# A change to a kernel

A Trainium2 kernel in Tile. Each change is traced through the code before it is run; then its result is given, and at the end why.

## The inputs

From the reference program:

~~~python
D_MODEL = 1024
BATCH = 1
SEQ = 128
DEPTH = 1
DEC_BATCH = 1
DEC_SEQ = 2048
PAST_LEN = 128
GRID_W = 64
D_MIX = D_MODEL
D_CONV = D_MIX // 2
D_MLSTM = D_MIX - D_CONV
N_HEADS = 4
HEAD_DIM = D_MLSTM // N_HEADS
N_GATES = 4 * N_HEADS
D_IN = 3 * D_CONV + 4 * D_MLSTM + N_GATES
D_FF = ((8 * D_MODEL // 3 + 127) // 128) * 128
CHUNK = 128
EPS = 1e-6
kernel_name = 'hymba_conv_mlstm_diffusion_step'
_drawn_inputs = setup_inputs
def setup_inputs(seed: int = 0) -> dict:
    key = jax.random.key(seed)
    ks = jax.random.split(key, 24)
    nrm = lambda k, shape, scale: scale * jax.random.normal(k, shape, jnp.float32)
    forget_bias = jnp.linspace(3.0, 6.0, N_HEADS)
    gate_offset = jnp.zeros((4, N_HEADS), jnp.float32).at[1].set(forget_bias).at[3].set(forget_bias)
    return {
        'x_prompt': nrm(ks[0], (BATCH, SEQ, D_MODEL), 1.0),
        'x_sample': nrm(ks[1], (DEC_BATCH, DEC_SEQ, D_MODEL), 1.0),
        'state_C': nrm(ks[2], (DEC_BATCH, DEPTH, 2, N_HEADS, HEAD_DIM, HEAD_DIM), 0.5),
        'state_n': nrm(ks[3], (DEC_BATCH, DEPTH, 2, N_HEADS, HEAD_DIM), 0.5),
        'state_m': nrm(ks[4], (DEC_BATCH, DEPTH, 2, N_HEADS), 1.0),
        'c': nrm(ks[5], (DEC_BATCH, D_MODEL), 1.0),
        'c_ctx': nrm(ks[6], (D_MODEL,), 1.0),
        'w_mod': nrm(ks[7], (DEPTH, D_MODEL, 6 * D_MODEL), D_MODEL ** -0.5),
        'b_mod': nrm(ks[8], (DEPTH, 6 * D_MODEL), 0.02),
        'norm1': 1.0 + nrm(ks[9], (DEPTH, D_MODEL), 0.02),
        'w_in': nrm(ks[10], (DEPTH, D_MODEL, D_IN), D_MODEL ** -0.5),
        'b_gate': gate_offset + nrm(ks[11], (DEPTH, 4, N_HEADS), 0.1),
        'conv_sc_w': nrm(ks[12], (DEPTH, 3, D_CONV), 3 ** -0.5),
        'conv_sc_b': nrm(ks[13], (DEPTH, D_CONV), 0.02),
        'mh_norm': 1.0 + nrm(ks[14], (DEPTH, D_MLSTM), 0.02),
        'w_out': nrm(ks[15], (DEPTH, D_MIX, D_MODEL), D_MIX ** -0.5),
        'norm2': 1.0 + nrm(ks[16], (DEPTH, D_MODEL), 0.02),
        'w_up': nrm(ks[17], (DEPTH, D_MODEL, 2 * D_FF), D_MODEL ** -0.5),
        'conv_ffn_w': nrm(ks[18], (DEPTH, 3, 2 * D_FF), 3 ** -0.5),
        'conv_ffn_b': nrm(ks[19], (DEPTH, 2 * D_FF), 0.02),
        'w_down': nrm(ks[20], (DEPTH, D_FF, D_MODEL), D_FF ** -0.5),
        'final_norm': 1.0 + nrm(ks[21], (D_MODEL,), 0.02),
    }
def setup_inputs(seed=0):
    import zlib
    import numpy as np
    out = dict(_drawn_inputs(seed))
    spreads = {}
    factors = {'state_C': 8.0,
     'state_n': 8.0,
     'state_m': 8.0,
     'conv_sc_b': 6.361,
     'mh_norm': 8.0,
     'norm2': 5.013,
     'conv_ffn_b': 6.142,
     'final_norm': 2.752}
    for name, (base, spread) in spreads.items():
        noise = np.random.default_rng([zlib.crc32(name.encode()), seed]).standard_normal(out[name].shape)
        drawn = base * np.exp(spread * noise) if base else spread * noise
        out[name] = __import__('jax').numpy.asarray(drawn.astype(out[name].dtype))
    for name, factor in factors.items():
        out[name] = (out[name] * factor).astype(out[name].dtype)
    return out
~~~

## The kernel

This version passes the check below. Parts that the changes do not touch are left out, as marked.

~~~python
from contextlib import ExitStack
from itertools import chain, count, islice
import numpy as np
import concourse.bass as bass
import concourse.tile as tile
from concourse import mybir
from concourse._compat import with_exitstack
F32 = mybir.dt.float32
F32R = mybir.dt.float32r
AF = mybir.ActivationFunctionType
ALU = mybir.AluOpType
AX = mybir.AxisListType
PSUM = bass.MemoryType.PSUM
DRAM = bass.MemoryType.DRAM
P = 128
D = 1024
KT = 8
NCH = 17
T = NCH * P
NL = 16
H = 4
# ... lines 22 to 24 left out
NB = 272
EPS = 1e-6
QS = 128 ** -0.5
NEG = -1.0e30
WN = 1056
BL = [(i, min(384, T - i)) for i in range(0, T, 384)]
NU = 1088
HALF = ((0, 288, 2), (1152, 512, 1))
SW = 2304
BA = (0, 1, 2)
BB = (3, 4, 5)
def bc(ap, shape):
    return ap.to_broadcast(shape)
def chunks(b):
    t0, n = BL[b]
    return range(t0 // P, (t0 + n) // P)
def spans(t0, t1):
    return [(a, b, v) for a, b, v in ((t0, min(t1, P), 0), (max(t0, P), t1, 1)) if a < b]
@with_exitstack
def hymba_kernel(ctx: ExitStack, tc: tile.TileContext, I, O):
    nc = tc.nc
    V, S, G, PE, Q = nc.vector, nc.scalar, nc.gpsimd, nc.tensor, nc.sync
    dr = ctx.enter_context(tc.tile_pool(name="dr", bufs=1, space=DRAM))
    cst = ctx.enter_context(tc.tile_pool(name="cst", bufs=1))
    pst = ctx.enter_context(tc.tile_pool(name="pst", bufs=1, space=PSUM))
    kD = dr.tile([H, P, T], F32, name="kD")
    qD = dr.tile([H, P, T], F32, name="qD")
    oD = dr.tile([H, P, T], F32, name="oD")
# ... lines 53 to 73 left out
    modT = cst.tile([P, 48, 2], F32, name="modT")
    ab = cst.tile([P, 2, KT, 2], F32, name="ab")
# ... lines 76 to 80 left out
    def run(g, side=None, every=1):
        for i, _ in enumerate(g):
            if side and i % every == 0:
                next(side, None)
    pin = tc.keep_in_program_order
    def in_order(first):
        behind = {}
        for i in nc.cur_bb.bb.instructions[first:]:
            if i.engine in behind:
                tc.add_manual_dep(i, behind[i.engine].name, mybir.DependencyInfo(
# ... lines 91 to 96 left out
    def load_w(src, n=1024):
        return split_w(get_w(src, n), n)
    def split_w(st, n=1024):
        wh = wp.tile([P, WN], F32R, name="wh")
        S.activation(wh[:, :n], st[:, :n], AF.Copy)
# ... lines 102 to 105 left out
    def affine(n, k0, k1):
        s0 = 8 if n == 0 else 32
        V.scalar_tensor_tensor(ab[:, n, k0:k1], modT[:, s0 + k0:s0 + k1, :], 1.0,
                               bc(nrm[:, n, k0:k1, None], [P, k1 - k0, 2]), op0=ALU.add, op1=ALU.mult)
    def inv_rms(ss, n, r):
# ... lines 111 to 115 left out
        for i0, i1, w in ((0, n // P, P), (n // P, nch, n % P)):
            if i0 < i1 and w:
                V.tensor_scalar(r[:w, i0:i1], ps[:w, i0:i1], 1.0 / D, EPS, op0=ALU.mult, op1=ALU.add)
                G.tensor_tensor(r[:w, i0:i1], r[:w, i0:i1], mhalf[:w, i0:i1], op=ALU.pow)
    def spread(r, n):
        ps = pst.tile([P, 512], F32, name="st")
        for i in range((n + P - 1) // P):
            w = min(P, n - i * P)
            PE.matmul(ps[:, i * P:i * P + w], bc(r[:w, i:i + 1], [w, P]), ident[:w, :w], start=True, stop=True)
        return ps
    def load_x(b, src, pool, name, bufs):
        t0, n = BL[b]
        xt = []
        for kh in range(2):
            x = pool.tile([P, 4, 384], F32, name=name, bufs=bufs)
            Q.dma_start(x[:, :, :n], src[4 * kh:4 * kh + 4, :, t0:t0 + n].rearrange("k p t -> p k t"))
            xt.append(x)
        return xt
    def rcol(b):
        t0, n = BL[b]
        return rc[:, t0 // P:(t0 + n) // P]
    def squares(b, xt):
        n = BL[b][1]
        ss = ssp.tile([P, 384], F32, name="ss")
        for k in range(KT):
            x = xt[k // 4][:, k % 4, :n]
# ... lines 142 to 148 left out
    def apply(b, xt, norm):
        t0, n = BL[b]
        rb = spread(rcol(b), n)
        hH, hL = h_pair()
        sh = 0 if norm == 0 else 24
        for k in range(KT):
            x = xt[k // 4][:, k % 4]
            for a, e, v in spans(t0, t0 + n):
                a, e = a - t0, e - t0
                V.scalar_tensor_tensor(x[:, a:e], x[:, a:e], ab[:, norm, k, v:v + 1], rb[:, a:e],
                                       op0=ALU.mult, op1=ALU.mult)
                sv = modT[:, sh + k, v:v + 1]
                if k % 2 == 0:
                    S.activation(hH[:, k, a:e], x[:, a:e], AF.Identity, bias=sv)
                    V.scalar_tensor_tensor(hL[:, k, a:e], x[:, a:e], sv, hH[:, k, a:e].bitcast(F32),
                                           op0=ALU.add, op1=ALU.subtract)
                else:
                    S.activation(x[:, a:e], x[:, a:e], AF.Identity, bias=sv)
                    S.activation(hH[:, k, a:e], x[:, a:e], AF.Copy)
                    G.tensor_sub(hL[:, k, a:e], x[:, a:e], hH[:, k, a:e].bitcast(F32))
        return hH, hL
    def h_pair():
        pool = hps[next(turn) % 3]
        return [pool.tile([P, KT, 384], F32R, name=n) for n in ("hH", "hL")]
    def make_h(b, src, norm):
        return apply(b, load_x(b, src, xp, "xt", 2), norm)
    def acc_tile():
        return pas[next(accs) % len(pas)].tile([P, 512], F32, name="acc")
    def gemm(w, h, n):
        (wh, wl), (hH, hL) = w, h
        acc = acc_tile()
        for k in range(KT):
# ... lines 181 to 183 left out
            PE.matmul(acc[:, :n], w_l, hH[:, k, :n], start=False, stop=(k == KT - 1))
        return acc
    ORDER = (6, 0, 1, 5, 2, 4, 3)
    def pieces(hf, q):
        t0, nb, _ = HALF[hf]
        if hf == 0:
            return (t0 + 2 * nb * q, t0 + 2 * nb * q + nb), nb, lambda kk: ((4 * q + kk) * nb, (4 * q + kk + 1) * nb)
        w = nb // 2
        return (t0 + w * q, t0 + w * q + nb), w, lambda kk: (kk * nb + q * w, kk * nb + (q + 1) * w)
    def sums(hf, pool, qs=range(2), direct=()):
        for q in qs:
            ts, w, cols_of = pieces(hf, q)
            nb = HALF[hf][1]
            h0, o = (ts[0], 0) if hf == 0 else (HALF[hf][0], ts[0] - HALF[hf][0])
            rb = pool.tile([P, 576], F32, name="rb", bufs=1)
            for i, s in enumerate(ts):
                ps = pst.tile([P, 512], F32, name="st")
                for c in range(s // P, (s + w - 1) // P + 1):
                    a, e = max(s, c * P), min(s + w, (c + 1) * P)
                    PE.matmul(ps[:, a - s:e - s], bc(rc[:, c:c + 1], [P, P]), ident[:, a - c * P:e - c * P],
                              start=True, stop=True)
                S.activation(rb[:, i * w:(i + 1) * w], ps[:, :w], AF.Copy)
            def load(kk):
                f = pool.tile([P, SW], F32, name="F", bufs=2)
                for i, k in ((4, kk + 4), (6, kk)):
# ... lines 209 to 227 stand in the diff
                G.tensor_sub(f[:, 2], f[:, 5], f[:, 7])
                V.tensor_sub(f[:, 3], f[:, 4], f[:, 1])
                c0, c1 = cols_of(kk)
                for i in direct:
# ... lines 232 to 242 stand in the diff
    def split(hf, i):
        put_f(get_f(hf, i), hf, i)
    def get_f(hf, i, parts=range(2)):
        f = fpool.tile([P, SW], F32, name="F", bufs=2)
        w = 2 * HALF[hf][1] * HALF[hf][2]
        o, n = parts[0] * w, len(parts) * w
        Q.dma_start(f[:, :n], tDs[hf][i, :, o:o + n])
        return f
    def put_f(f, hf, i, parts=range(2)):
        w = 2 * HALF[hf][1] * HALF[hf][2]
        o = parts[0] * w
        th, tl = slots[i]
        for p in parts:
            q = slice(p * w, (p + 1) * w)
            x = f[:, p * w - o:(p + 1) * w - o]
            S.activation(th[:, q], x, AF.Copy)
            V.tensor_sub(tl[:, q], x, th[:, q].bitcast(F32))
    def get_up(j):
        st = fp.tile([P, 2, 1024], F32, name="st", bufs=2)
        for m in range(2):
            Q.dma_start(st[:, m], I["w_up"][m * FT + j])
        return st
    def weights(st):
        a11, a12, a21, a22 = (st[:, m, k:k + 512] for m in range(2) for k in (0, 512))
        s = fp.tile([P, 512], F32, name="s", bufs=1)
        def part(a, on_pool):
            wh = fp.tile([P, 512], F32R, name="wh", bufs=3)
            wl = fp.tile([P, 512], F32R, name="wl", bufs=3)
            S.activation(wh, a, AF.Copy)
# ... lines 272 to 280 left out
    def stages(st):
        for hf in range(2):
            for j in range(FT):
                for i, w in enumerate(weights(st if hf + j == 0 else get_up(j))):
# ... lines 285 to 287 left out
    with ExitStack() as ph1:
        wp = ph1.enter_context(tc.tile_pool(name="wp", bufs=4))
        xp = ph1.enter_context(tc.tile_pool(name="xp", bufs=2))
        pas = [ph1.enter_context(tc.tile_pool(name="pa", bufs=2, space=PSUM))]
        sqp = ph1.enter_context(tc.tile_pool(name="sqp", bufs=2))
        rp = ph1.enter_context(tc.tile_pool(name="rp", bufs=6))
# ... lines 294 to 296 left out
        rq = ph0.enter_context(tc.tile_pool(name="rq", bufs=2))
        phr = ExitStack()
        gp = phr.enter_context(tc.tile_pool(name="gp", bufs=1, side="right"))
        php = ExitStack()
        pas.append(php.enter_context(tc.tile_pool(name="pa1", bufs=2, space=PSUM)))
# ... lines 302 to 307 left out
        def load_vg(j):
            return [load_w(I["w_vg"][j, kk], WN) for kk in range(2)]
        def vg(blocks, hs, ws):
            for b in blocks:
                hH, hL = hs[b]
                for j in range(2):
                    for c in chunks(b):
                        o = c * P - BL[b][0]
                        acc = acc_tile()
                        for k in range(KT):
                            w_h, w_l = (x[:, (k % 4) * 264:(k % 4 + 1) * 264] for x in ws[2 * j + k // 4])
                            a_h, a_l = hH[:, k, o:o + P], hL[:, k, o:o + P]
# ... lines 320 to 326 stand in the diff
                        V.tensor_add(gates[:, c, j * 8:(j + 1) * 8], acc[:, 256:264],
                                     bgate[:, j * 8:(j + 1) * 8])
                        yield
        def head(w, b, h, hs, dst, func, scale):
            t0, n = BL[b]
            acc = gemm(w, hs[b], n)
            r = rp.tile([P, 384], F32, name="row")
            S.activation(r[:, :n], acc[:, :n], func, scale=scale)
            if func == AF.Sigmoid:
                S.activation(r[:, :n], r[:, :n], AF.Copy, scale=mhn[:, h:h + 1])
            Q.dma_start(dst[h][:, t0:t0 + n], r[:, :n])
        def heads(blocks, hs, w0, dst, func, scale, by_block=False):
            if by_block:
                ws = [load_w(I["w_in"][w0 + h]) for h in range(H)]
                for b in blocks:
                    for h in range(H):
                        head(ws[h], b, h, hs, dst, func, scale)
                        yield
                return
            for h in range(H):
                w = load_w(I["w_in"][w0 + h])
# ... lines 348 to 357 stand in the diff
                    Q.dma_start(yD[m][:, t0:t0 + n], yr[:, :n])
                stores.clear()
            def get():
                for src in islice(todo, 1):
                    got.append(get_w(src))
            def split():
                if got:
                    ws.append(split_w(got.pop(0)))
            for m in range(4):
                wc, wx, wb = ws[:3]
                del ws[:3]
# ... lines 369 to 376 stand in the diff
                    if j < 2:
# ... lines 378 to 384 stand in the diff
                    S.activation(yr[:, :n], cr[:, :n], AF.Identity, bias=scw[:, m, 3:4], scale=scw[:, m, 1:2])
                    for s0, s1, v in spans(t0, t0 + n):
                        w = GW if v else P
                        uu = cr[:, s0 - t0:s1 - t0].rearrange("p (r w) -> p r w", w=w)
                        yy = yr[:, s0 - t0:s1 - t0].rearrange("p (r w) -> p r w", w=w)
                        V.scalar_tensor_tensor(yy[:, :, 1:], uu[:, :, :w - 1], scw[:, m, 0:1],
                                               yy[:, :, 1:], op0=ALU.mult, op1=ALU.add)
                        V.scalar_tensor_tensor(yy[:, :, :w - 1], uu[:, :, 1:], scw[:, m, 2:3],
# ... lines 393 to 401 stand in the diff
                    if j == 0:
# ... lines 403 to 410 stand in the diff
            r = rc[:, BL[grp[0]][0] // P:sum(BL[grp[-1]]) // P]
            ps = pst.tile([P, 512], F32, name="st")
            cols = [(ss, o) for b, ss in zip(grp, sss) for o in range(0, BL[b][1], P)]
            for i, (ss, o) in enumerate(cols):
                PE.matmul(ps[:, i:i + 1], ss[:, o:o + P], ones[:, 0:1], start=True, stop=True)
# ... lines 416 to 458 stand in the diff
                    _, m, b = steps[k]
                    t0, n = BL[b]
                    xr = rp.tile([P, 384], F32, name="row")
                    Q.dma_start(xr[:, :n], I["x"][m][:, t0:t0 + n])
                    rows.append(xr)
            def close(b, m, xr):
                t0, n = BL[b]
                Q.dma_start(xD[m][:, t0:t0 + n], xr[:, :n])
                if m == 0:
                    second = b in grps[1]
                    sq = sss[b] = (rq if second else ssp).tile([P, 384], F32, name="cr" if second else "ss")
                else:
                    sq = sqp.tile([P, 384], F32, name="sq")
                S.activation(sq[:, :n], xr[:, :n], AF.Square)
                return b, m, sq
            def add(b, m, sq):
# ... lines 475 to 489 stand in the diff
                if len(behind) > 1:
                    squared.append(close(*behind.pop(0)))
                if k + 4 < len(steps):
                    if k % 4 < 2:
                        got.append(get_w(I["w_out"][steps[k - k % 4 + 4 + k % 4][1]]))
# ... lines 495 to 521 stand in the diff
            def mod_pe(mt):
                st = stp.tile([P, 1024], F32, name="wm", bufs=5)
                Q.dma_start(st, I["w_mod"][mt])
                ps = acc_tile()
                for k in range(KT):
                    PE.matmul(ps[:, :P], st[:, k * P:(k + 1) * P], bc(csil[:, k, None, :], [P, 64, 2]),
                              start=(k == 0), stop=(k == KT - 1))
                V.tensor_scalar(modT[:, mt, :], ps[:, :2], bmod[:, mt:mt + 1], None, op0=ALU.add)
            def mods(k0, k1):
# ... lines 531 to 534 left out
            Q.dma_start(bmod, I["b_mod"])
            mod_pe(8)
            Q.dma_start(nrm, I["norms"])
            mod_pe(0)
            affine(0, 0, 1)
            Q.dma_start(ident, I["ident"])
            mods(1, 2)
            xs = {3: load_x(3, I["x"], xp, "xt", 2)}
            ss = squares(3, xs[3])
            mods(2, 4)
            ws = load_vg(0)
            inv_rms(ss, 384, rcol(3))
            mods(4, 8)
            hs[3] = apply(3, xs[3], 0)
            ws += load_vg(1)
            Q.dma_start(bgate, I["b_gate"].to_broadcast([P, 16]))
            cB = stp.tile([P, 2, 1024], F32, name="cB")
            def late():
                Q.dma_start(scw, I["conv_sc_w"])
                Q.dma_start(mhn, I["mh_norm"])
                Q.dma_start(maskN, I["maskN"])
                Q.dma_start(fw, I["conv_ffn"])
                Q.dma_start(cB.rearrange("p v f -> p (v f)"), I["cr"].to_broadcast([P, 2048]))
                S.activation(cB, cB, AF.Silu)
            def mod_dve():
                for mt in range(16, 48):
                    st = stp.tile([P, 1024], F32, name="wm", bufs=5)
                    Q.dma_start(st, I["w_modr"][mt - 16])
                    t = stp.tile([P, 2], F32, name="mt", bufs=2)
                    for v in range(2):
                        jk = pm.tile([P, 2, 512], F32, name="y")
                        V.scalar_tensor_tensor(jk.rearrange("p a b -> p (a b)"), st, 1.0, cB[:, v], op0=ALU.mult, op1=ALU.mult,
                                               accum_out=t[:, v:v + 1])
                    V.tensor_scalar(modT[:, mt, :], t, bmod[:, mt:mt + 1], None, op0=ALU.add)
                    if mt == 39:
                        affine(1, 0, KT)
                    yield
            def prep(b):
                xs[b] = load_x(b, I["x"], stp, "xs", 4)
                ss = squares(b, xs[b])
                yield
                inv_rms(ss, BL[b][1], rcol(b))
                yield
                hs[b] = apply(b, xs[b], 0)
                yield
            def first_stats(mod):
                for b in BA:
                    ss = squares(b, load_x(b, I["x"], xp, "xt", 2))
                    yield
                    yield from islice(mod, 3)
                    inv_rms(ss, BL[b][1], rcol(b))
                    yield
            def down_sums():
                n = KH * P // 2
                todo = [(m, q) for m in range(4) for q in range(2)]
                def load(m, q):
                    t = []
                    for mm, oo in ((m + 4, (n * 2, 0)), (m, (0, n * 2))):
                        x = stp.tile([P, 4, 384], F32, name="xs", bufs=4).rearrange("p a b -> p (a b)")
                        for i, o in enumerate(oo):
                            y = x[:, i * n:(i + 1) * n]
                            pin(Q.dma_start(y, I["w_down"][mm][:, o + q * n:o + (q + 1) * n]))
                            t.append(y)
                    return t
                t = load(*todo[0])
                yield
                for k, (m, q) in enumerate(todo):
                    nt = load(*todo[k + 1]) if k < 7 else None
# ... lines 603 to 610 left out
                    for i, x in enumerate((a22, a11, a21, a12)):
                        Q.dma_start(wsD[i, m][:, q * n:(q + 1) * n], x)
                    t = nt
            late()
            mod = mod_dve()
            side = chain(first_stats(mod), mod, down_sums())
            run(vg((3,), hs, ws), prep(4))
            run(vg((4,), hs, ws), prep(5))
            run(vg((5,), hs, ws))
            run(heads(BB, hs, 16, kD, AF.Copy, 1.0), side)
            run(heads(BB, hs, 12, qD, AF.Copy, QS), side)
            run(shortconv(BB, hs), side)
            go = heads(BB, hs, 20, oD, AF.Sigmoid, 1.0, by_block=True)
            for b in BA:
                run(islice(go, 4), side)
                hs[b] = make_h(b, I["x"], 0)
            run(side)
        ml = phr.enter_context(tc.tile_pool(name="ml", bufs=1, side="right"))
        WG, EM, AC = range(3)
        def row_scans(ls, ir, groups, m_in, dst):
            b = gt.tile([P, P], F32, name="rb")
# ... lines 632 to 666 left out
        def gate_phase():
# ... lines 668 to 683 left out
                ps = pm.tile([P, 512], F32, name="S")
# ... lines 685 to 690 left out
                ps = pm.tile([P, 512], F32, name="S")
# ... lines 692 to 707 left out
                ps = pm.tile([P, 512], F32, name="S")
# ... lines 709 to 713 left out
            o, dec, _ = yield from row_scans(ls, ir, [(0, 64), (64, 128)], lat_m, nD[H:])
            yield
            cols = ml.tile([P, 3, P], F32, name="cols")
            ps = pm.tile([P, 512], F32, name="S")
# ... lines 718 to 720 left out
            ps = pm.tile([P, 512], F32, name="S")
            PE.matmul(ps[:, :P], bc(dec[:, 0:1], [P, P]), ident, start=True, stop=True)
            decB = ml.tile([P, P], F32, name="decB")
# ... lines 724 to 732 left out
                ps = pm.tile([P, 512], F32, name="S")
# ... lines 734 to 738 left out
            o2, _, nl2 = yield from row_scans(ls2, ir2, [(0, 4), (32, 36)], ctx_m, nD[:H])
# ... lines 740 to 748 left out
            return cols, colc, decB
# ... lines 750 to 752 left out
        def load2(pool, name, src, c, hp, bufs=3):
# ... lines 754 to 760 left out
        class Sums:
            def __init__(self, c, hp):
                self.c, self.hp = c, hp
            def load(self):
                self.k2, self.v2 = load2(ml, "k2", kD, self.c + 1, self.hp), load_v(self.c + 1, self.hp)
            def first(self):
                c, hp = self.c, self.hp
                wg = colsel(colc if c < 0 else cols, WG, max(c, 0), hp)
                ps = pm.tile([P, 512], F32, name="S")
# ... lines 770 to 772 left out
                S.activation(self.kT, ps[:, :256], AF.Copy)
                self.vw = ms.tile([P, 2, 2, 129], F32, name="vw", bufs=3)
                V.tensor_tensor(self.vw, bc(self.v2[:, :, None, :], [P, 2, 2, 129]),
                                bc(wg[:, :, :, None], [P, 2, 2, 129]), op=ALU.mult)
            def second(self):
# ... lines 778 to 782 left out
                if c < 0:
                    so = ml.tile([P, 2, 2, 129], F32, name="sb", bufs=4)
                    S.activation(so.rearrange("p h d n -> p h (d n)"), pk[:, :, :258], AF.Copy)
                    Q.dma_start(O["s"][:, 2 * hp:2 * hp + 2], so)
                    return
                sb = sbs[hp]
                S.activation(sb[:, :, 0, :], pk[:, :, :129], AF.Copy)
                if c:
                    nsb = ml.tile([P, 2, 2, 129], F32, name="sb", bufs=4)
                    for h in range(2):
                        r = 64 + c * 4 + 2 * hp + h
                        V.scalar_tensor_tensor(nsb[:, h, 1, :], sb[:, h, 1, :], decB[:, r:r + 1],
                                               pk[:, h, 129:258], op0=ALU.mult, op1=ALU.add)
                    sbs[hp] = nsb
                Q.dma_start(sD[hp, c], sb)
        class Mix:
            def __init__(self, c, hp):
                self.c, self.hp = c, hp
                self.cols = colc if c < 0 else cols
            def load(self):
                c, hp = self.c, self.hp
                self.k2, self.v2 = load2(ml, "k2", kD, c + 1, hp), load_v(c + 1, hp)
                self.q2 = load2(mb, "q2", qD, c + 1, hp)
                if c >= 0:
                    self.sb = ml.tile([P, 2, 2, 129], F32, name="sb", bufs=4)
                    Q.dma_start(self.sb, sD[hp, c])
            def rows(self):
# ... lines 810 to 814 left out
            def mask(self):
                W = self.R[:, :, 0]
                G.tensor_add(W, W, bc(maskN[:, None], [P, 2, 2, P]))
            def exps(self):
                c, hp, W = self.c, self.hp, self.R[:, :, 0]
                acol = colsel(self.cols, AC, max(c, 0), hp)
                for h in range(2):
                    for d in range(2):
                        S.activation(W[:, h, d], W[:, h, d], AF.Exp, bias=acol[:, h, d:d + 1])
            def scores(self):
                self.psS = pm.tile([P, 512], F32, name="S")
                for h in range(2):
                    PE.matmul(self.psS[:, h * P:(h + 1) * P], self.k2[:, h], self.q2[:, h], start=True, stop=True)
            def queries(self):
                if self.c >= 0:
                    Z = self.R[:, :, 1]
                    V.tensor_tensor(Z, Z, bc(self.q2[:, :, None, :], [P, 2, 2, P]), op=ALU.mult)
            def weigh(self):
                W = self.R[:, :, 0]
                V.tensor_tensor(W, bc(self.psS[:, :256].rearrange("p (h t) -> p h t", h=2)[:, :, None, :],
                                      [P, 2, 2, P]), W, op=ALU.mult)
            def out(self):
                c, sf = self.c, sfs[self.hp]
                self.y = y = pm.tile([P, 2, 512], F32, name="y", bufs=2)
                for h in range(2):
                    for d in range(2):
                        o = y[:, h, d * 129:(d + 1) * 129]
                        if c >= 0:
                            PE.matmul(o, self.R[:, h, 1, d], sf[:, h] if d == 0 else self.sb[:, h, 1],
# ... lines 844 to 855 stand in the diff
                V.scalar_tensor_tensor(den, yv[:, :, :, 128], -1.0, den, op0=ALU.mult, op1=ALU.max)
                V.reciprocal(den, den)
            def heads(self):
                yv, den = self.yv, self.den
                hv = self.hv = mb.tile([P, 2, P], F32, name="hv", bufs=4)
                ss = self.ss = mb.tile([P, 2], F32, name="hss", bufs=2)
                sj = mb.tile([P, P], F32, name="sj", bufs=2)
                for h in range(2):
                    S.activation(hv[:, h], yv[:, h, 0, :P], AF.Copy, scale=den[:, h, 0:1])
                for h in range(2):
                    V.scalar_tensor_tensor(hv[:, h], yv[:, h, 1, :P], den[:, h, 1:2], hv[:, h],
# ... lines 867 to 872 stand in the diff
                G.tensor_tensor(ss, ss, mhalf[:, :2], op=ALU.pow)
            def scale(self):
                for h in range(2):
                    S.activation(self.hv[:, h], self.hv[:, h], AF.Copy, scale=self.ss[:, h:h + 1])
            def gate(self):
                self.o2 = load2(mb, "o2", oD, self.c + 1, self.hp, 5)
            def turn(self):
                self.psT = pst.tile([P, 512], F32, name="st")
                for h in range(2):
                    PE.transpose(self.psT[:, h * P:(h + 1) * P], self.hv[:, h], ident)
            def third(self):
                o2 = self.o2
                V.tensor_tensor(o2, self.psT[:, :256].rearrange("p (h t) -> p h t", h=2), o2, op=ALU.mult)
            def last(self):
                hp, t0 = self.hp, (self.c + 1) * P
                Q.dma_start(yD[4 + 2 * hp:6 + 2 * hp, :, t0:t0 + P].rearrange("h d t -> d h t"), self.o2)
                if hp:
                    done.add(self.c + 1)
        def weave(units, fill, rate, stages):
            n = len(units)
            for i in range(-max(k for k, _ in stages), n + 4):
# ... lines 894 to 896 left out
                if -1 <= i < n + 3:
                    for _ in range(int((i + 2) * rate) - int((i + 1) * rate)):
                        next(fill, None)
        run(vg(BA, hs, load_vg(0) + load_vg(1)))
        with tc.tile_pool(name="gt", bufs=1, side="right") as gt:
            gph = gate_phase()
            kh = heads(BA, hs, 16, kD, AF.Copy, 1.0)
            while True:
                try:
                    next(gph)
                except StopIteration as e:
                    cols, colc, decB = e.value
                    break
                next(kh, None)
                next(kh, None)
            run(kh)
        php.close()
        del pas[1]
        pm = phr.enter_context(tc.tile_pool(name="pm1", bufs=1, space=PSUM))
        sbs, sfs = [], []
        for hp in range(2):
            sb = ml.tile([P, 2, 2, 129], F32, name="sb", bufs=4)
            Q.dma_start(sb[:, :, 1, :], I["state"][:, 1, 2 * hp:2 * hp + 2, :])
            sbs.append(sb)
            sf = ml.tile([P, 2, 129], F32, name=f"sf{hp}")
            Q.dma_start(sf, I["state"][:, 0, 2 * hp:2 * hp + 2, :])
# ... lines 923 to 960 stand in the diff
    cur = {}
    def load_u(x, g, p, c, j, half):
        a, e = CK[c]
        t0 = (2 * g + p) * PN + half * NB
        x = x[:, :(e - a) * NB]
        Q.dma_start(x.rearrange("p (j t) -> p j t", t=NB),
                    uD[j * KH + a:j * KH + e, :, t0:t0 + NB].rearrange("j p t -> p j t"))
        return x
    def first_forms():
        for cs_ in (((0, 0), (0, 1)), ((0, 2), (1, 0))):
            f, o = fpool.tile([P, SW], F32, name="F", bufs=2), 0
# ... lines 972 to 975 left out
    with ph2:
# ... lines 977 to 979 left out
        slots.update({i: slot(i, "left") for i in ORDER[2:]})
        def conv(hf, j, ra, rg):
            n, r0 = NU, hf * GW
            t2 = up.tile([P, 2, NU], F32, name="tt", bufs=1)
            def tap(o, i, w):
                V.scalar_tensor_tensor(o, i, w, o, op0=ALU.mult, op1=ALU.add)
            for h, raw in ((0, ra), (1, rg)):
# ... lines 987 to 989 left out
                S.activation(t[:, :n], raw[:, r0:r0 + n], AF.Identity, bias=bb, scale=w1)
# ... lines 991 to 1007 left out
        side = sums(1, fpool)
        cv = iter(())
        while ahead:
            nxt = next(prods, None)
            if nxt:
                ahead.append(nxt)
            hf, j, i, (wh, wl) = ahead.pop(0)
            if i == 0:
                bank = {}
                raw = [up.tile([P, NU + GW], F32, name=f"raw{m}") for m in range(2)]
                _, nb, npair = HALF[hf]
# ... lines 1019 to 1024 left out
            if late and i == 4:
                late.pop()()
# ... lines 1027 to 1031 left out
            for p in range(npair):
# ... lines 1033 to 1035 left out
                for kk in range(4):
                    c0 = (4 * p + kk) * nb
                    rh, rl = (t[:, c0:c0 + nb] for t in slots[ORDER[i]])
                    w = slice(kk * P, (kk + 1) * P)
                    PE.matmul(acc, wh[:, w], rh, start=(kk == 0 and i in (0, 1, 5)), stop=False, skip_group_check=True)
                    PE.matmul(acc, wh[:, w], rl, start=False, stop=False, skip_group_check=True)
                    PE.matmul(acc, wl[:, w], rh, start=False, stop=(kk == 3), skip_group_check=True)
                if i < 3:
# ... lines 1044 to 1046 left out
                    S.activation(cp[i, p], acc, AF.Copy)
# ... lines 1048 to 1050 left out
                if other is None:
                    S.activation(dst, acc, AF.Copy)
# ... lines 1053 to 1056 left out
            next(cv, None)
            if i == 6:
                for _ in cv:
                    pass
                cv = conv(hf, j, *raw)
                if not hf:
                    next(side, None)
    with ExitStack() as ph3:
        def right(name, bufs=1):
            return ph3.enter_context(tc.tile_pool(name=name, bufs=bufs, side="right"))
        dw, bslot = [right("dw0", 2)], [[right(f"db0{c}") for c in range(3)]]
        bslot += [[right(f"db{i}{c}") for c in range(3)] for i in (1, 2)]
        dw += [right("dw1", 2), right("dw2", 2)]
        db = right("db")
        wturn, bturn = count(), count()
        pd = ph3.enter_context(tc.tile_pool(name="pd", bufs=6, space=PSUM))
        def weights_d(i, m):
# ... lines 1074 to 1076 left out
            ws, pool = [], dw[next(wturn) % 3]
# ... lines 1078 to 1113 left out
        nb.append([parts(cur[1, c], c) for c in range(3)])
        phu.close()
        dp = ph3.enter_context(tc.tile_pool(name="dp", bufs=2))
        outs, ss = {}, {}
# ... lines 1118 to 1138 left out
        def finish(g, p, half, outs, ss):
# ... lines 1140 to 1142 left out
            rb = spread(r, NB)
# ... lines 1144 to 1148 left out
        def blocks(m, p):
            return [outs[mm, p][:, h * NB:(h + 1) * NB] for mm in (m, m + 4) for h in range(2)]
        SEQ = ((0, 0), (0, 1), (1, 0), (1, 1), (2, 0), (3, 0), (2, 1), (3, 1))
        after = iter(())
        for g in range(2):
            for i in range(7):
                ws, bs = {0: nw}, nb
                nxt = (g, i + 1) if i < 6 else (g + 1, 0) if g == 0 else None
                nb, pend = [[], []], []
                for k, (m, p) in enumerate(SEQ):
# ... lines 1159 to 1175 left out
                    if i == 0:
                        outs[m, p] = dp.tile([P, PN], F32, name="top", bufs=10)
# ... lines 1178 to 1180 left out
                    else:
                        if i == 2:
                            outs[m + 4, p] = dp.tile([P, PN], F32, name="bot", bufs=9)
# ... lines 1184 to 1214 left out
_SHAPES = {"y": (KT, P, T), "s": (P, H, 2, 129), "m": (2, H)}
# ... lines 1216 to 1238 left out
        "w_in": tiles(np.concatenate([w[:, :2560], w[:, 3072:3584]], 1)),
# ... lines 1240 to 1246 left out
        "w_out": tiles(w_out[0]),
# ... lines 1248 to 1251 left out
def kernel(**inputs):
# ... lines 1253 to 1259 left out
    outs = {k: nc.dram_tensor(f"out_{k}", s, F32, kind="ExternalOutput").ap() for k, s in _SHAPES.items()}
# ... lines 1261 to 1272 left out
~~~

## The check

Each version is built for the chip and then run in the instruction-level simulator with its race detector on. The run must end, and the outputs must be finite and agree with the reference within bounds. A version can fail by a data race, a semaphore race, a deadlock, NaN or inf, wrong values, a read of memory that it has not written, or a refusal by the build. The simulator fills memory that was never written with NaN and refuses most reads of bytes that still belong to an earlier tile. Tile gives a tile its slot at its first write; tiles of one tag take their slots in the order in which the code first writes them, while other ready work may be reordered; a deadlock over slots is found when the kernel is built.

## Change 1, to the kernel above

~~~diff
--- before.py
+++ after.py
@@ -209,19 +209,20 @@
                     Q.dma_start(f[:, i * w:(i + 2) * w].rearrange("p (b t) -> p b t", b=2),
                                 xD[k][:, h0:h0 + 2 * nb].rearrange("p (b t) -> p b t", b=2)[:, :, o:o + w])
                 return f
-            nf = load(0)
+            fs = [load(0), load(1)]
             yield
             for kk in range(4):
-                f = nf
-                if kk < 3:
-                    nf = load(kk + 1)
-                for i, k in ((4, kk + 4), (6, kk)):
-                    x = f[:, i * w:(i + 2) * w]
-                    for i0, n, v in ((0, P, 0), (P, 2 * w - P, 1)) if ts[0] == 0 else ((0, 2 * w, 1),):
-                        e = i0 + n
-                        V.scalar_tensor_tensor(x[:, i0:e], x[:, i0:e], ab[:, 1, k, v:v + 1], rb[:, i0:e],
-                                               op0=ALU.mult, op1=ALU.mult)
-                        S.activation(x[:, i0:e], x[:, i0:e], AF.Identity, bias=modT[:, 24 + k, v:v + 1])
+                f = fs.pop(0)
+                x = f[:, 4 * w:8 * w].rearrange("p (a t) -> p a t", a=2)
+                V.tensor_tensor(x, x, bc(rb[:, None, :2 * w], [P, 2, 2 * w]), op=ALU.mult)
+                for i, k in enumerate((kk + 4, kk)):
+                    for a, e, v in spans(ts[0], ts[0] + 2 * w):
+                        a, e = a - ts[0], e - ts[0]
+                        S.activation(x[:, i, a:e], x[:, i, a:e], AF.Identity, bias=modT[:, 24 + k, v:v + 1],
+                                     scale=ab[:, 1, k, v:v + 1])
+                if kk in (1, 2):
+                    fs.append(load(kk + 1))
+                yield
                 f = f[:, :8 * w].rearrange("p (i t) -> p i t", t=w)
                 V.tensor_sub(f[:, 0], f[:, 7], f[:, 6])
                 V.tensor_sub(f[:, 1], f[:, 5], f[:, 0])
@@ -232,11 +233,9 @@
                     th, tl = slots[i]
                     S.activation(th[:, c0:c1], f[:, i], AF.Copy)
                     V.tensor_sub(tl[:, c0:c1], f[:, i], th[:, c0:c1].bitcast(F32))
-                yield
                 i0, i1 = int(0 in direct), 7 - int(6 in direct)
                 Q.dma_start(tDs[hf][i0:i1, :, c0:c1].rearrange("i p t -> p i t"), f[:, i0:i1])
-                if kk < 3:
-                    yield
+                yield
     def slot(i, side):
         pool = ph2.enter_context(tc.tile_pool(name=f"t{i}", bufs=1, side=side))
         return [pool.tile([P, SW], F32R, name=n) for n in ("tH", "tL")]
@@ -320,7 +319,7 @@
                             PE.matmul(acc[:, :264], a_h, w_h, start=(k == 0), stop=False)
                             PE.matmul(acc[:, :264], a_h, w_l, start=False, stop=False)
                             PE.matmul(acc[:, :264], a_l, w_h, start=False, stop=(k == KT - 1))
-                        r = rq.tile([P, 2, 129], F32, name="rv", bufs=4)
+                        r = rp.tile([P, 384], F32, name="row")[:, :258].rearrange("p (h d) -> p h d", h=2)
                         G.memset(r[:, :, 128:129], 1.0)
                         S.activation(r[:, :, :P], acc[:, :256].rearrange("p (h d) -> p h d", h=2), AF.Copy)
                         Q.dma_start(vD[c][:, 2 * j:2 * j + 2], r)
@@ -348,10 +347,13 @@
                 for b in blocks:
                     head(w, b, h, hs, dst, func, scale)
                     yield
-        def shortconv(blocks, hs, then=None, more=(), ws=None):
+        def first_w(blocks):
+            return [load_w(I["w_in"][o]) for o in (4, 8, 0)]
+        def shortconv(blocks, hs, more=(), ws=None, hook=None):
             todo = chain((I["w_in"][o + m] for m in range(4) for o in (4, 8, 0)), more)
-            ws = [] if ws is None else ws
-            ws += [load_w(next(todo)) for _ in range(3)]
+            ws = first_w(blocks) if ws is None else ws
+            todo = islice(todo, 3, None)
+            hook = hook or (lambda late=False: None)
             got, stores = [], []
             def store():
                 for m, t0, n, yr in stores:
@@ -369,8 +371,7 @@
                 for j, b in enumerate(blocks):
                     t0, n = BL[b]
                     store()
-                    if then and m == 3 and j:
-                        then(j - 1, 0)
+                    hook()
                     acc = gemm(wc, hs[b], n)
                     cr = rq.tile([P, 384], F32, name="cr")
                     S.activation(cr[:, :n], acc[:, :n], AF.Copy)
@@ -378,7 +379,9 @@
                         get()
                     else:
                         split()
-                    yield
+                    hook(True)
+                    yield
+                    hook()
                     acc = gemm(wx, hs[b], n)
                     V.tensor_tensor(cr[:, :n], acc[:, :n], cr[:, :n], op=ALU.mult)
                     yr = rq.tile([P, 384], F32, name="yr")
@@ -393,9 +396,9 @@
                                                yy[:, :, :w - 1], op0=ALU.mult, op1=ALU.add)
                     if j == 2:
                         split()
-                    if then and m == 3 and j:
-                        then(j - 1, 1)
-                    yield
+                    hook(True)
+                    yield
+                    hook()
                     acc = gemm(wb, hs[b], n)
                     V.tensor_tensor(yr[:, :n], acc[:, :n], yr[:, :n], op=ALU.mult)
                     stores.append((m, t0, n, yr))
@@ -403,8 +406,7 @@
                         split()
                     elif j == 1:
                         get()
-                    if then and m == 3 and j:
-                        then(j - 1, 2)
+                    hook(True)
                     yield
             store()
         def stats(grp, sss):
@@ -416,43 +418,39 @@
             V.tensor_scalar(r, ps[:, :len(cols)], 1.0 / D, EPS, op0=ALU.mult, op1=ALU.add)
             G.tensor_tensor(r, r, bc(mhalf[:, 0:1], [P, len(cols)]), op=ALU.pow)
         done, early = set(), {}
-        def get_y(b):
-            assert done >= set(chunks(b))
-            t0, n = BL[b]
-            yts = []
-            for kh in range(2):
-                yt = xp.tile([P, 4, 384], F32, name="xt")
+        class Feed:
+            def __init__(self, grps):
+                self.step, self.plan, self.yt = 0, {}, {}
+                for g, (a, b) in enumerate(grps):
+                    for b_, at in ((a, ((-8, 0, self.load, 1), (-6, 0, self.load, 0), (-6, 1, self.lead, 1),
+                                        (-5, 0, self.trail, (4, 5)), (-4, 0, self.trail, (6, 7)), (-4, 1, self.lead, 0),
+                                        (-3, 0, self.trail, (0, 1)), (-2, 0, self.trail, (2, 3)))),
+                                   (b, ((-3, 0, self.load, 1), (-2, 1, self.load, 0), (-2, 1, self.lead, 1),
+                                        (-1, 0, self.trail, (4, 5, 6)), (-1, 1, self.lead, 0),
+                                        (0, 0, self.trail, (7, 0, 1)), (1, 0, self.trail, (2, 3))))):
+                        for k, late, f, arg in at:
+                            self.plan.setdefault((36 + 16 * g + k, late), []).append((f, b_, arg))
+            def __call__(self, late=False):
+                for f, b, arg in self.plan.get((self.step, int(late)), ()):
+                    f(b, arg)
+                self.step += late
+            def load(self, b, kh):
+                assert done >= set(chunks(b))
+                t0, n = BL[b]
+                yt = self.yt[b, kh] = xp.tile([P, 4, 384], F32, name="xt")
                 Q.dma_start(yt[:, :, :n], yD[4 * kh:4 * kh + 4, :, t0:t0 + n].rearrange("k p t -> p k t"))
-                yts.append(yt)
-            return yts
-        def split_y(b, yts, kh):
-            n = BL[b][1]
-            if kh == 0:
-                early[b] = h_pair()
-            yH, yL = early[b]
-            for k in range(4):
-                S.activation(yH[:, 4 * kh + k, :n], yts[kh][:, k, :n], AF.Copy)
-                V.tensor_sub(yL[:, 4 * kh + k, :n], yts[kh][:, k, :n], yH[:, 4 * kh + k, :n].bitcast(F32))
-        held_y = {}
-        def load_y(b, step):
-            if step == 0:
-                held_y[b] = get_y(b)
-                if b:
-                    next(outs)
-            else:
-                split_y(b, held_y[b], step - 1)
-        def next_y(grp, ready):
-            for b, may in zip(grp, ready):
-                while not done >= set(chunks(b)):
-                    yield
-                yts = get_y(b)
-                yield
-                for kh in range(2):
-                    while not may():
-                        yield
-                    split_y(b, yts, kh)
-                    yield
-        def out_proj(grps, defer, ws):
+            def lead(self, b, kh):
+                n = BL[b][1]
+                if kh:
+                    early[b] = h_pair()
+                for k in range(4):
+                    S.activation(early[b][0][:, 4 * kh + k, :n], self.yt[b, kh][:, k, :n], AF.Copy)
+            def trail(self, b, ks):
+                n = BL[b][1]
+                yH, yL = early[b]
+                for k in ks:
+                    V.tensor_sub(yL[:, k, :n], self.yt[b, k // 4][:, k % 4, :n], yH[:, k, :n].bitcast(F32))
+        def out_proj(grps, defer, ws, hook):
             steps = [(g, m, b) for g, grp in enumerate(grps) for mp in range(0, KT, 2) for b in grp for m in (mp, mp + 1)]
             def load_r(k):
                 if k < len(steps):
@@ -475,15 +473,13 @@
                 n = BL[b][1]
                 if m:
                     V.tensor_add(sss[b][:, :n], sss[b][:, :n], sq[:, :n])
-            rows, got, behind, squared, held, sss, past = [], [], [], [], [], {}, set()
+            rows, got, behind, squared, held, sss = [], [], [], [], [], {}
             for k in range(2):
                 load_r(k)
-            ny = iter(())
             yield
             for k, (g, m, b) in enumerate(steps):
                 grp, (t0, n) = grps[g], BL[b]
-                if k % 16 == 0 and g + 1 < len(grps):
-                    ny = next_y(grps[g + 1], (lambda: True, lambda b=grp[0]: (b, KT - 1) in past))
+                hook()
                 load_r(k + 2)
                 while squared:
                     add(*squared.pop())
@@ -495,27 +491,24 @@
                     else:
                         ws.append(split_w(got.pop(0)))
                 w, xr = ws[m % 2], rows.pop(0)
-                if k % 16 >= 5:
-                    next(ny, None)
                 acc = gemm(w, early[b], n)
                 if k % 4 == 3:
                     del ws[:2]
-                if held and k == held[0] + 5:
+                if held and k == held[0] + 4:
                     stats(held[1], [sss[b] for b in held[1]])
                     held = []
                 for a, e, v in spans(t0, t0 + n):
                     a, e = a - t0, e - t0
                     V.scalar_tensor_tensor(xr[:, a:e], acc[:, a:e], modT[:, 16 + m, v:v + 1], xr[:, a:e],
                                            op0=ALU.mult, op1=ALU.add)
-                past.add((b, m))
                 behind.append((b, m, xr))
                 if k % 16 == 15:
-                    run(ny)
                     held = [k, grp]
                 if k == len(steps) - 1:
                     for x in squared + [close(*x) for x in behind]:
                         add(*x)
                     defer.append(lambda: stats(grp, [sss[b] for b in grp]))
+                hook(True)
                 yield
         hs = {}
         with tc.tile_pool(name="start", bufs=1, side="right") as stp:
@@ -844,12 +837,7 @@
                                       start=True, stop=False)
                         PE.matmul(o, self.R[:, h, 0, d], self.v2[:, h], start=c < 0, stop=True)
             def denom(self):
-                c, hp, sf = self.c, self.hp, sfs[self.hp]
-                if 0 <= c < NL - 1:
-                    for h in range(2):
-                        r = c * 4 + 2 * hp + h
-                        V.scalar_tensor_tensor(sf[:, h], sf[:, h], decB[:, r:r + 1], self.sb[:, h, 0],
-                                               op0=ALU.mult, op1=ALU.add)
+                c, hp = self.c, self.hp
                 yv = self.yv = self.y[:, :, :258].rearrange("p h (d n) -> p h d n", d=2)
                 den = self.den = mb.tile([P, 2, 2], F32, name="den", bufs=2)
                 V.tensor_tensor(den, yv[:, :, :, 128], colsel(self.cols, EM, max(c, 0), hp), op=ALU.max)
@@ -867,6 +855,13 @@
                                            op0=ALU.mult, op1=ALU.add)
                 for h in range(2):
                     S.activation(sj, hv[:, h], AF.Square, scale=QS, accum_out=ss[:, h:h + 1])
+            def state(self):
+                c, hp, sf = self.c, self.hp, sfs[self.hp]
+                if 0 <= c < NL - 1:
+                    for h in range(2):
+                        r = c * 4 + 2 * hp + h
+                        V.scalar_tensor_tensor(sf[:, h], sf[:, h], decB[:, r:r + 1], self.sb[:, h, 0],
+                                               op0=ALU.mult, op1=ALU.add)
             def norm(self):
                 ss = self.ss
                 G.tensor_scalar(ss, ss, EPS, None, op0=ALU.add)
@@ -923,38 +918,44 @@
             sfs.append(sf)
         late = []
         wo = []
-        outs = out_proj(((0, 1), (2, 3), (4, 5)), late, wo)
-        fill = chain(heads(BA, hs, 12, qD, AF.Copy, QS), heads(BA, hs, 20, oD, AF.Sigmoid, 1.0))
+        grps = ((0, 1), (2, 3), (4, 5))
+        feed = Feed(grps)
+        outs = out_proj(grps, late, wo, feed)
+        feed.plan.setdefault((33, 0), []).append((lambda *_: next(outs), None, None))
+        og = heads(BA, hs, 20, oD, AF.Sigmoid, 1.0)
+        def ahead_w():
+            wo.extend(first_w(BA))
+            return
+            yield
+        fill = chain(heads(BA, hs, 12, qD, AF.Copy, QS), islice(og, 10), ahead_w(), og)
         with tc.tile_pool(name="ms", bufs=1, side="right") as ms:
             weave([Sums(c, hp) for c in range(NL - 1, -2, -1) for hp in range(2)], fill, 0.65,
                   ((-2, "second"), (0, "first"), (2, "load")))
         run(fill)
-        fill = chain(shortconv(BA, hs, load_y, [I["w_out"][m] for m in range(2)], wo), islice(outs, 37))
+        fill = chain(shortconv(BA, hs, [I["w_out"][m] for m in range(2)], wo, feed), outs)
         mb = phr.enter_context(tc.tile_pool(name="mb", bufs=1, side="right"))
         first = len(nc.cur_bb.bb.instructions)
         weave([Mix(c, hp) for c in range(-1, NL) for hp in range(2)], fill, 1.6,
               ((2, "load"), (2, "rows"), (-2, "gate"), (-4, "last"), (1, "mask"),
                (-1, "out"), (0, "scores"), (-3, "turn"), (0, "queries"), (-2, "norm"), (-1, "denom"), (0, "weigh"),
-               (-3, "third"), (-1, "heads"), (-2, "scale"), (1, "exps")))
+               (-3, "third"), (-1, "heads"), (-1, "state"), (-2, "scale"), (1, "exps")))
         phr.close()
+        def until(k, side):
+            while feed.step < 36 + k:
+                next(fill)
+                next(side, None)
+            run(side)
         fpool = phf.enter_context(tc.tile_pool(name="fpool", bufs=1, side="right"))
-        slots = {6: slot(6, "right")}
-        side = sums(0, fpool, (0,), (6,))
-        for _ in fill:
-            next(side, None)
+        slots = {i: slot(i, "right") for i in (6, 0)}
+        until(36, sums(0, fpool, (0,), (6, 0)))
+        run(islice(fill, 1))
         ph0.close()
-        slots[0] = slot(0, "right")
         fp = ph2.enter_context(tc.tile_pool(name="fp", bufs=1, side="right"))
         st = get_up(0)
-        for _ in chain(side, sums(0, fpool, (1,), (6, 0))):
-            run(islice(outs, 1))
-        f = get_f(0, 0, (0,))
-        run(islice(outs, 1))
-        put_f(f, 0, 0, (0,))
-        run(islice(outs, 1))
+        until(46, sums(0, fpool, (1,), (6, 0)))
         prods = stages(st)
         ahead = [next(prods) for _ in range(2)]
-        run(outs)
+        run(fill)
         in_order(first)
     CK = ((0, 4), (4, 8), (8, KH))
     PN = 2 * NB
~~~

### Trace

Step 1. The diff, hunk by hunk.
- `sums`: two "F" loads up front, `rb` multiply on V over both halves, scale and bias on S, one more yield per q.
- `vg`: the value row moves from `rq` "rv" to `rp` "row".
- `shortconv`: `first_w`, `hook` replaces `then`, `todo` skips 3.
- `Feed` replaces `get_y`, `split_y`, `load_y`, `next_y`; it touches "xt", `early`, the `hps` pairs.
- `out_proj`: hook calls, stats at `held[0] + 4`.
- `Mix.denom` loses the `sf` update, which moves to `state`.
- Driver: `ahead_w`, `until`, slot 0 opened with slot 6 before `ph0.close()`, `get_f(0, 0, (0,))` removed.

Step 2. `sums` ring, "F" bufs=2. Trip 0 pops tile 0. Trip 1 pops tile 1, then `load(2)` takes tile 0's slot, whose last reader, the `tDs` store, was written in trip 0. Trip 2 pops tile 2 and `load(3)` takes tile 1's slot. Trip 3 pops tile 3. Four loads, four pops.

Step 3. `sums` arithmetic. Half 0, w=288: x is f[:,1152:2304] as [P,2,576]; half 1, w=256: f[:,1024:2048] as [P,2,512]. Part 0 holds k=kk+4 and part 1 holds k=kk, matching `enumerate((kk + 4, kk))`. For q=0, `spans(0, 576)` gives (0,128,0),(128,576,1); q=1 gives only v=1. In half 1 the two pieces are 512 apart, but both lie above 128, so the single v=1 span is right. (x·rb)·ab + mod equals the old form. Both V inputs are SBUF on 128 partitions from partition 0, and S takes [P,1] pointers for scale and bias.

Step 4. Does `sums(1)` still finish in time? It has 18 yields and its last store is made in call 18. Half 0 makes one call per j, with FT = 2816/128 = 22. The lines that fetch half 1's forms are left out; the last store moves from call 17 to 18 of 22.

Step 5. `vg` rows. [P,384] cut to 258 and viewed as [P,2,129]; the memset fills column 128, S the rest, then the store. Each is written and stored at once, so six slots cannot wedge.

Step 6. `ahead_w` and "wh"/"wl", with pool bufs=4. `islice(og, 10)` ends inside head 3 after its first block, with that weight alive. `first_w` adds three: four live in four slots, and heads 0 to 2 have no readers left. The remaining two items of `og` follow. `shortconv` gets `wo` holding w_in 4, 8, 0, and `todo` skips exactly those. At the end `wo` holds w_out 0 and 1, the same list that `out_proj` reads.

Step 7. Step numbering. `shortconv` makes 4·3·3 = 36 `hook(True)` calls, so `out_proj` step k is 36+k. Fill call s+1 runs step s; call 37 runs the last `store()` and then k=0, since `next(outs)` at (33, 0) has primed the generator.

Step 8. Do the `done` asserts hold? After index i, int((i+2)·1.6) calls have been made. Taking a unit's stage offset as its index distance, as the stage list suggests (weave's body is left out), chunk q is done at i=2q+5.
- Block 0: done at 9, load in call 29, i=17.
- Block 1: done at 15, call 34, i=20.
- Block 2: done at 21, call 45, i=27.
- Block 3: done at 27, call 50, i=30.
- Block 4: load in call 61, after the weave's 60 calls. Block 5 is later still.

Step 9. Are the convolution halves of `yD` stored before `load(b, 0)`? Block 0, m=3 is appended at step 29 and stored by `store()` at step 30, which stands before `hook()`; the load is at (30, 0). Block 1 is appended at 32, stored at 33, loaded at (34, late). Block 2 is stored in call 37, loaded at 46. The closest case is closed by `store()` preceding `hook()`.

Step 10. "xt", bufs=2. Order a1(-8), a0(-6), b1(-3), b0(-2 late). a1's last reader is trail (6,7) at -4; a0's is trail (2,3) at (-2, 0), before b0. b0 ends at +1, and the next a1 is at +8. Every trail follows its lead: 4,5 after -6 late, 0,1 after -4 late; for b, 7,0,1 after -1 late.

Step 11. `hps` pairs. Turns 6 to 11 give blocks 0..5 pools 0,1,2,0,1,2. Block 0's lead at step 30 follows hs[0]'s last use, 29. Block 1: 34 against 32. Block 2: 46 against 35. Block 3: 50 late against early[0]'s last use at k=13, step 49. Block 4: 62 against 51. Block 5: 66 against k=29, step 65. Low parts are complete before use: block 1 at step 37 for 38; block 5 at 69 for 70.

Step 12. Stats at +4. The square of step 15 is made at 17 and added at 18; stats run at 19. For group 1, close at 33, add at 34, stats at 35. `until(36)` runs k to 35 and `islice(fill, 1)` runs 36, so the "cr" tiles of `rq` are finished before `ph0.close()`. `sums(0, .., (0,))` begins after k=23, past group 0's stats at 19; q=1 begins after group 1's stats. `until(46)` leaves k=46 and 47 to `run(fill)`, so `next(fill)` cannot run out.

Step 13. Slot 0 content. With `direct` (6, 0) on both q, columns 0:1152 and 1152:2304 are written directly and `tDs[0][0]` is never written. The only printed reader of that part, `get_f(0, 0, (0,))`, is gone; whether a left-out line reads it does not show, and its second half was already unwritten.

Step 14. `state`. Unit i-1 runs out, denom, heads, state in the same index; the next `out` of that hp is two indices later. `sb` has four slots for units i-1..i+2, and unit i-2 ended its use one index earlier.

Step 15. Space. t0 (18432 B) now coexists with `ph0`. Right side then: F 18432, rb 2304, t6 18432, t0 18432 = 57600 B. The passing start phase had stp of 20480+8192+24576+64 = 53312 B plus `gp`, beside a left side larger by rv's 4128 B. The new peak is therefore start's peak plus 160 B minus `gp`. The contents of `gp` are left out; gates alone, if there, are 17·16·4 = 1088 B. The total itself cannot be formed, but nothing printed exceeds it. The right stack order fpool, t6, t0, fp is unchanged.

Step 16. Weighing. No fault was met. The riskiest new access is `Feed.load(0, 0)` at step 30 reading `yD[3]`, closed by `store()` before `hook()`. The space beside `ph0` is the residual risk. The forecast is a pass.

Verdict before the run: it passes the check (chance of passing: 84 in 100).

### Result

The version passed the check. It also gave the right result on a Trainium2 chip.

## Why change 1 passed

A near version produced NaN or inf:

~~~text
NonfiniteError: yD_69 has 49152 nan elements, 25%
~~~

From that version to this one:

~~~diff
--- before.py
+++ after.py
@@ -371,6 +371,6 @@
                 for j, b in enumerate(blocks):
                     t0, n = BL[b]
+                    store()
                     hook()
-                    store()
                     acc = gemm(wc, hs[b], n)
                     cr = rq.tile([P, 384], F32, name="cr")
@@ -423,10 +423,10 @@
                 self.step, self.plan, self.yt = 0, {}, {}
                 for g, (a, b) in enumerate(grps):
-                    for b_, at in ((a, ((-8, 0, self.load, 0), (-8, 0, self.load, 1), (-6, 1, self.lead, 0),
-                                        (-5, 0, self.trail, range(3)), (-5, 1, self.lead, 1),
-                                        (-4, 0, self.trail, range(3, 6)), (-3, 0, self.trail, range(6, 8)))),
-                                   (b, ((-3, 0, self.load, 0), (-2, 0, self.load, 1), (-2, 1, self.lead, 0),
-                                        (-1, 0, self.trail, range(3)), (-1, 1, self.lead, 1),
-                                        (0, 0, self.trail, range(3, 6)), (1, 0, self.trail, range(6, 8))))):
+                    for b_, at in ((a, ((-8, 0, self.load, 1), (-6, 0, self.load, 0), (-6, 1, self.lead, 1),
+                                        (-5, 0, self.trail, (4, 5)), (-4, 0, self.trail, (6, 7)), (-4, 1, self.lead, 0),
+                                        (-3, 0, self.trail, (0, 1)), (-2, 0, self.trail, (2, 3)))),
+                                   (b, ((-3, 0, self.load, 1), (-2, 1, self.load, 0), (-2, 1, self.lead, 1),
+                                        (-1, 0, self.trail, (4, 5, 6)), (-1, 1, self.lead, 0),
+                                        (0, 0, self.trail, (7, 0, 1)), (1, 0, self.trail, (2, 3))))):
                         for k, late, f, arg in at:
                             self.plan.setdefault((36 + 16 * g + k, late), []).append((f, b_, arg))
@@ -442,5 +442,5 @@
             def lead(self, b, kh):
                 n = BL[b][1]
-                if kh == 0:
+                if kh:
                     early[b] = h_pair()
                 for k in range(4):
~~~

The easiest break was `load(b, 0)`, which reads `yD[0:4]`. Its assert on `done` covers only the mLSTM rows that `last` stores. The row `yD[3]` comes from `shortconv` at m=3, and nothing but program order puts its store before the load.

For block 0, `stores.append((m, t0, n, yr))` runs at step 29 and `store()` at step 30. The load `(-6, 0, self.load, 0)` also falls at step 30, and there `store()` stands before `hook()`. For block 1 the append is at 32, the store at 33, and the load at 34 late.

The near version planned `(-8, 0, self.load, 0)`, which is step 28, before block 0's row was computed. It also planned block 1's load at step 33 with `hook()` ahead of `store()`.

Either load would see one missing row in four: 128·384 = 49152 elements, 25% of 4·128·384 = 196608, exactly the message. The message does not name the block; block 0 at step 28 is likely, being written first.

The deciding rule comes from the code: a load written before the store is not ordered behind it. The NaN fill is the simulator's, as the check states.

The trace in hindsight. The forecast was right. Step 9 decided it, with the correct steps 29/30 and 32/33/34, and the near version's message confirms that risk.

Step 15 is false in "rv's 4128 B" and "plus 160 B": tiles are padded to 32 bytes, so 1032 becomes 1056, four make 4224, and 57600 − 53312 − 4224 = 64. The step did pad the small "mt" tiles.

The recounts of steps 2 to 14 hold.

Steps 4, 8, 13 and 15 leaned on left-out lines: half 1's fetches, the body of `weave`, other readers of `tDs`, and the contents of `gp`. The result settles these doubts for this version: the build found space, the `done` asserts held, and no needed part of `tDs` was missing.

To carry over. When a prefetch from DRAM is moved earlier in a hand-numbered schedule, number the store of every row it reads, including rows its assert does not cover, and check the order of store and hook within the same step.
